# A change to a kernel

A Trainium2 kernel in raw Bass. Each change is traced through the code before it is run; then its result is given, and at the end why.

## The inputs

From the reference program:

~~~python
D_MODEL = 1024
BATCH = 1
SEQ = 512
DEPTH = 2
DEC_BATCH = 8
DEC_SEQ = 1
PAST_LEN = 1024
PAGE_SIZE = 128
SB_HEADS = 8
SB_HEAD_DIM = 64
D_SB = SB_HEADS * SB_HEAD_DIM
Q_BLOCK = 128
SB_BIAS_INIT = -7.0
POOL_WINDOWS = (2, 4, 8, 16)
N_POOL_GROUPS = len(POOL_WINDOWS)
D_POOL = D_MODEL // 2
POOL_GD = D_POOL // N_POOL_GROUPS
POOL_HIST = max(POOL_WINDOWS) - 1
D_CONV = D_MODEL
CONV_WIDTH = 31
CONV_HIST = CONV_WIDTH - 1
N_EXPERT_GROUPS = 4
EXPERTS_PER_GROUP = 4
N_EXPERTS = N_EXPERT_GROUPS * EXPERTS_PER_GROUP
TOP_K_IN_GROUP = 2
D_EXPERT = D_MODEL // 2
D_PLE = 256
N_AB_LAYERS = (DEPTH + 1) // 2
N_C_LAYERS = DEPTH // 2
EPS = 1e-6
kernel_name = 'stickbreak_pool_conformer_hmoe_decoder_step'
~~~

The reference program's inputs, by name, type and shape:

~~~text
x_prompt: float32 [1, 512, 1024]
x_sample: float32 [8, 1, 1024]
p_prompt: float32 [2, 1, 512, 256]
p_sample: float32 [2, 8, 1, 256]
cache_k: float32 [1, 80, 128, 8, 64]
cache_v: float32 [1, 80, 128, 8, 64]
state_pool: float32 [1, 8, 15, 512]
state_conv: float32 [1, 8, 30, 1024]
page_table: int32 [8, 8]
norm_mix: float32 [2, 1024]
norm_ffn: float32 [2, 1024]
norm_final: float32 [1024]
w_in_ab: float32 [1, 1024, 2048]
sb_bias: float32 [1, 8]
w_pool: float32 [1, 4, 128, 128]
pool_scale: float32 [1, 512]
w_out_ab: float32 [1, 1024, 1024]
w_in_c: float32 [1, 1024, 2048]
w_dw: float32 [1, 31, 1024]
b_dw: float32 [1, 1024]
ln_g_c: float32 [1, 1024]
ln_b_c: float32 [1, 1024]
w_out_c: float32 [1, 1024, 1024]
w_rg: float32 [2, 1024, 4]
b_rg: float32 [2, 4]
w_re: float32 [2, 1024, 16]
b_re: float32 [2, 16]
w_gate_e: float32 [2, 16, 1024, 512]
w_up_e: float32 [2, 16, 1024, 512]
w_down_e: float32 [2, 16, 512, 1024]
w_ple: float32 [2, 256, 1024]
w_ple_gate: float32 [2, 1024, 1024]
b_ple_gate: float32 [2, 1024]
g_ple_gate: float32 [2, 1024]
~~~

## The kernel

This version passes the check below. Parts that the changes do not touch are left out, as marked.

~~~python
from contextlib import ExitStack
import concourse.bass as bass
from concourse import mybir
ALU = mybir.AluOpType
ACT = mybir.ActivationFunctionType
F32 = mybir.dt.float32
R32 = mybir.dt.float32r
I32 = mybir.dt.int32
AX = mybir.AxisListType.X
P = 128
D = 1024
KT = D // P
TP, TS = 512, 8
T = TP + TS
HALF = T // 2
RT, NRT = 104, 5
SBH, DH = 8, 64
PAGES, PAGE = 8, 128
KEYS = 8
PIECES = 4
SUB = PAGE // KEYS
N_PHYS = 80
DPOOL, PW = 512, (2, 4, 8, 16)
HIST = 15
CW, CHIST = 31, 30
NG, NPG = 4, 4
NE = NG * NPG
F = 512
FT = F // P
DPLE = 256
EPS = 1e-6
CAP = 128
BLK = 5
EXTRA = (2 * T - 1) // CAP
UNUSED = float(1 << 20)
RING = 6
HU = 2048
NHU = 6 * NE
PAD = 16
CPAD = 30
EARLY = 13
QUADS = 8
CONV_DVE = 4
GATHERS = 3
MULT = 1.0 / D
G_MIX, G_FFN, G_FIN, B_DW, LN_G, LN_B, B_PG, G_PG, P_SC = 0, 16, 32, 40, 48, 56, 64, 80, 96
N_PRM = 100
def unit_plan():
    units = [("w_in_ab", c) for c in (0, 1, 3, 2)]
    units += [("k", b) for b in range(TS)] + [("v", b) for b in range(TS)]
    units += [("w_out_ab", c) for c in range(2)]
    first_expert = []
    for layer in range(2):
        if layer:
            units += [("w_in_c", c) for c in (0, 2, 1, 3)] + [("w_out_c", c) for c in range(2)]
        first_expert.append(len(units))
        units += [("gate", layer, 0), ("up", layer, 0)]
        for e in range(1, NE):
            units += [("gate", layer, e), ("up", layer, e), ("down", layer, e - 1)]
        units += [("down", layer, NE - 1)]
        units += [("w_ple", layer), ("y", layer, 0), ("y", layer, 1), ("w_pg", layer, 0), ("w_pg", layer, 1)]
        units += [("gparts", layer, 0), ("glow", layer), ("gparts", layer, 1)]
    return units, first_expert
UNITS, FIRST_EXPERT = unit_plan()
UNIT = {u: n for n, u in enumerate(UNITS)}
SLOT = [n % RING for n in range(len(UNITS))]
SLOT[0:22] = (0, 1, 2, 3) + (4, 5, 0, 4, 5, 0, 4, 5) + (1, 2, 3, 0, 4, 5, 1, 2) + (3, 0)
def is_cache(u):
    return u[0] in "kv"
def is_rows(u):
    return u[0] in ("y", "gparts", "glow")
def landed_count(n):
    kind = is_cache(UNITS[n])
    return sum(is_cache(UNITS[m]) == kind and not is_rows(UNITS[m]) and SLOT[m] == SLOT[n] for m in range(n + 1))
def unit_before(n):
    return max((m for m in range(n) if SLOT[m] == SLOT[n]), default=None)
def dense_plan():
    order = [("x", i, "dve") for i in (4, 0, 1)] + [("params", 0, "dve")] + [("x", i, "dve") for i in (2, 3)]
    def norm(i):
        order.append(("norm", i, "act"))
    def moe(layer):
# ... lines 82 to 89 stand in the diff
            order.append(("pvalue", (layer, m), "dve"))
            if m >= 3:
                order.append(("combine", (layer, m - 4 if m >= 4 else 4), "dve"))
    def ple(layer):
        order.append(("pgate", (layer, 0), "dve"))
        norm(2 if layer == 0 else 5)
        order.extend(("pgate", (layer, m), "dve") for m in range(1, KT))
    order.append(("q", 0, "dve"))
    norm(0)
    order.append(("qrow", 0, "act"))
    order += [("q", m, "dve") for m in range(1, 4)]
    order += [("k", m, "dve") for m in range(4)] + [("u", 0, "dve")] + [("krow", i, "act") for i in range(3)]
    order += [("u", m, "dve") for m in range(1, 4)] + [("srow", 0, "act"), ("urow", 0, "dve"), ("taps", 0, "dve")]
    order += [("v", i, "act") for i in (0, 2, 1)]
    order += [("poolproj", m, "dve") for m in range(4)] + [("wout", m, "dve") for m in range(KT)]
    moe(0)
    ple(0)
    for m in range(KT):
        order.append(("cg", m, "dve"))
        if not m:
            norm(3)
        order.append(("ca", m, "dve"))
        if not m:
            order += [("chist", i, "dve") for i in range(2)]
    order += [("convp", (CONV_DVE, i), "act") for i in range(2)]
    for m in range(CONV_DVE, KT):
        order += [("convp", (m + 1, i), "act") for i in range(2)] if m + 1 < KT else []
        order += [("conv", m, "act")]
    order += [("mean", 0, "act"), ("var", 0, "act"), ("crow", 0, "act"), ("csrow", 0, "act")]
    order += [("woutc", m, "dve") for m in range(KT)]
    moe(1)
    ple(1)
    norm(6)
    order += [("y", i, "dve" if i % 2 else "act") for i in range(5)]
    jobs, drains = {}, {"act": 0, "dve": 0}
    for n, (name, i, engine) in enumerate(order):
        drains[engine] += 1
        jobs[(name, i)] = (n, engine, drains[engine])
    return jobs
JOBS = dense_plan()
BY_NUMBER = sorted(JOBS.values())
def decoder_step(nc, a, out):
    with ExitStack() as ctx:
        def sb(name, shape, dt=F32):
            return ctx.enter_context(nc.sbuf_tensor(name, shape, dt))
        def sb_parts(name, shape):
            with nc.sbuf_tensor(name, shape, F32) as whole:
                pass
            parts = sb(name + "_parts", shape, R32)
            return whole, parts
        def sem(name):
            return ctx.enter_context(nc.semaphore(name))
        x_rows = [nc.dram_tensor(f"x_rows{i}", (T, D), F32, kind="Internal").ap() for i in range(2)]
        y_rows = [nc.dram_tensor(f"y_rows{i}", (2 * T, D), F32, kind="Internal").ap() for i in range(2)]
        w_rows = [nc.dram_tensor(f"w_rows{i}", (2, T), F32, kind="Internal").ap() for i in range(2)]
        q_rows = nc.dram_tensor("q_rows", (TS, 512), F32, kind="Internal").ap()
        ps = ctx.enter_context(nc.psum_tensor("ps", [P, 8, 512], F32))
        ps_flat = ps[:].rearrange("p a b -> p (a b)")
        def slot(n):
            return ps[:, 2 * (n % 4):2 * (n % 4) + 2, :]
        hT = sb("hT", [P, KT, T])
        xnT, xnT_r = sb_parts("xnT", [P, KT, T])
        slots = [sb_parts(f"ring{i}", [P, 4096]) for i in range(RING)]
        sq = sb("sq", [P, 2, 528])
        rms = sb("rms", [P, T])
        rstd = sb("rstd", [P, T])
        ident = sb("ident", [P, P])
        tri = sb("tri", [P, P])
        before = sb("before", [P, P])
        ones = sb("ones", [P, P])
        prm = sb("prm", [P, N_PRM])
        wdw = sb("wdw", [P, KT, CW])
        wpool = sb("wpool", [P, 4, P])
        eps = sb("eps", [P, 1])
        one = sb("one", [P, 1])
        sbb = sb("sbb", [P, SBH])
        cfix = sb("cfix", [P, 4, 16])
        tab_i = sb("tab_i", [P, 2, NE * BLK], I32)
        idx = sb("idx", [P, 2, 1], I32)
        flag = sb("flag", [1, 1], I32)
        extra = sb("extra", [1, 2, EXTRA], I32)
        wts = sb("wts", [RT, 2, NRT])
# ... lines 172 to 178 left out
        rtok = sb("rtok", [P, 2, NRT])
        part_of = sb("part_of", [P, 1], I32)
        cache_row = sb("cache_row", [P, TS], I32)
        after = sb("after", [P, P])
        fold = sb("fold", [P, 32])
        arena, arena_r = sb_parts("arena", [P, 16100])
# ... lines 185 to 211 left out
        v_tok = ar(NRT, 512)
# ... lines 213 to 224 left out
        k_tok = ar(NRT, 512)
# ... lines 226 to 262 left out
        lg = ar(NRT, 20, rows=RT)
        rs = ar(40, NRT * 4, rows=RT)
        m12 = ar(2 * NRT * NG * NPG, rows=RT).rearrange("p (k i g e) -> p k i g e", k=2, i=NRT, g=NG)
        mt = ar(2 * NRT * NG * NPG, rows=RT).rearrange("p (k i g e) -> p k i g e", k=2, i=NRT, g=NG)
        cnt = ar(NRT, NE, rows=RT)
# ... lines 268 to 270 left out
        vals = ar(2, NRT, rows=RT)
# ... lines 272 to 313 left out
        s_filled = sem("s_filled")
        s_drained = {"act": sem("s_drained_act"), "dve": sem("s_drained_dve")}
        s_dve = sem("s_dve")
# ... lines 317 to 350 left out
        s_yg = [sem(f"s_yg{i}") for i in range(NRT)]
# ... lines 352 to 377 left out
        def drain_wait(eng, name, i):
            n = JOBS[(name, i)][0]
            eng.wait_ge(s_filled, n + 1)
# ... lines 381 to 405 left out
        def used_wait(eng, n):
# ... lines 407 to 416 left out
            else:
# ... lines 418 to 423 left out
                eng.wait_ge(s_filled, JOBS[last][0] + 1)
# ... lines 425 to 543 left out
        def _(pool):
# ... lines 545 to 594 left out
            pool.wait_ge(s_filled, JOBS[("params", 0)][0] + 1)
# ... lines 596 to 644 left out
            for layer in range(2):
# ... lines 646 to 659 left out
                link(pool.iota(vals, [[T, 2], [RT, NRT]], base=1, channel_multiplier=1,
# ... lines 661 to 678 left out
                pool.wait_ge(s_xr, 16 * NRT * (layer + 1))
# ... lines 680 to 728 left out
                if layer == 0:
                    pool.wait_ge(s_filled, JOBS[("combine", (layer, 3))][0] + 1)
# ... lines 731 to 744 left out
                    pool.wait_ge(s_filled, JOBS[("chist", 1)][0] + 1)
# ... lines 746 to 753 left out
        def _(act):
# ... lines 755 to 888 left out
            for layer in range(2):
# ... lines 890 to 899 left out
                norm_factor(rs[:, 21, 0:NRT], s[0:RT, 0, 0:NRT], RT).then_inc(s_drained["act"], 1)
                act.wait_ge(s_drained["act"], JOBS[("norm", i)][2])
                for i in range(NRT):
# ... lines 903 to 907 left out
                for n in range(2):
                    act.wait_ge(s_ri, 2 * layer + n + 1)
                    v = rs[:, 0, :] if n == 0 else rs[:, 1, 0:NRT]
# ... lines 911 to 951 left out
                act.wait_ge(s_filled, JOBS[("rows", (layer, NRT - 1))][0] + 1)
                high_part(0, 0, free=False)
                high_part(1, 0, free=False)
                act.wait_ge(s_filled, JOBS[("table", layer)][0] + 1)
                act.wait_ge(s_xr, 16 * NRT * (layer + 1))
# ... lines 957 to 987 left out
                def gate_high(q):
                    if q == 1:
                        used_wait(act, UNIT[("y", layer, 0)])
                    elif q > 1:
                        act.wait_ge(s_filled, JOBS[("pgate", (layer, 2 * q - 3))][0] + 1)
# ... lines 993 to 1092 left out
        def _(dve):
# ... lines 1094 to 1267 left out
            def pool_projection(m):
                s = ps[:, 0:2, :]
                dve.wait_ge(s_filled, JOBS[("poolproj", m)][0] + 1)
# ... lines 1271 to 1286 left out
                    pool_projection(2)
                sample_out(2 * p + 1)
                if p < 3:
                    stick_lengths(2 * p + 3)
                attend_out(p)
                if p == 2:
                    pool_projection(0)
            dve.wait_ge(s_turned, TS)
            for odd in range(2):
                rows = slice(64 * odd, 64 * odd + 64)
                own = ps_flat[rows, 2816 + odd:3080 + odd].rearrange("p (j x) -> p j x", j=4)[:, :, 0:TS * SBH:SBH]
                ins = v.tensor_copy(xnT[rows, 0:4, TP:T], own)
            ins.then_inc(s_own, 1)
            pool_projection(3)
            def add_to_h(name, i, m):
                s = drain_wait(dve, name, i)
                v.tensor_tensor(two(hT[:, m, :]), two(hT[:, m, :]), halves(s), ALU.add).then_inc(s_drained["dve"], 1)
            def router_weights(layer):
                dve.wait_ge(s_rin, 64 * (layer + 1))
                link(v.memset(wrg, 0.0))
                gains = prm[:, G_FFN + 8 * layer:G_FFN + 8 * layer + KT]
                v.tensor_tensor(wrg[:, :, 0:20], wr, gains.unsqueeze(2).broadcast_to([P, KT, 20]), ALU.mult
                                ).then_inc(s_wrg, 1)
            for m in range(KT):
                add_to_h("wout", m, m)
                if m:
                    add_square(1, m - 1)
                if m == 4:
                    router_weights(0)
            add_square(1, KT - 1)
            for layer in range(2):
                dve.wait_ge(s_rc, layer + 1)
                b4 = lambda t: t.unsqueeze(2).broadcast_to([RT, NRT, 4])
                dve.wait_ge(s_drained["act"], JOBS[("norm", 1 if layer == 0 else 4)][2])
                s = drain_wait(dve, "turned", layer)
                raw = s[0:RT, 0, 0:NRT * 20].rearrange("p (i c) -> p i c", c=20)
                link(v.tensor_tensor(lg, raw, rs[:, 21, 0:NRT].unsqueeze(2).broadcast_to([RT, NRT, 20]),
                                     ALU.mult))
                v.tensor_tensor(lg, lg, br.unsqueeze(1).broadcast_to([RT, NRT, 20]), ALU.add
                                ).then_inc(s_drained["dve"], 1)
                dve.wait_ge(s_drained["dve"], JOBS[("turned", layer)][2])
                gl = lg[:, :, 0:NG]
                r5 = lambda n: rs[:, n, 0:NRT]
                r20 = lambda n: rs[:, n, :].rearrange("p (i c) -> p i c", c=4)
                pr = prio.unsqueeze(1).broadcast_to([RT, NRT, 4])
                def first_max(x, top, hot, t):
                    link(v.tensor_reduce(top, x, AX, ALU.max))
                    link(v.tensor_tensor(t, x, b4(top), ALU.is_equal))
                    link(v.tensor_tensor(t, t, pr, ALU.mult))
                    link(v.tensor_reduce(r5(9), t, AX, ALU.max))
                    link(v.tensor_tensor(hot, t, b4(r5(9)), ALU.is_equal))
                first_max(gl, r5(2), r20(3), r20(4))
                v.tensor_tensor(r20(0), gl, b4(r5(2)), ALU.subtract).then_inc(s_ri, 1)
                goh = r20(3).unsqueeze(3).broadcast_to([RT, NRT, NG, NPG])
                link(v.tensor_tensor(mt[:, 0], lg[:, :, NG:].rearrange("p i (g e) -> p i g e", g=NG), goh, ALU.mult))
                link(v.tensor_reduce(r20(5), mt[:, 0].rearrange("p i g e -> p i e g"), AX, ALU.add))
                first_max(r20(5), r5(6), r20(7), r20(4))
                link(v.scalar_tensor_tensor(r20(8), r20(7), -3e38, r20(5), ALU.mult, ALU.add))
                first_max(r20(8), r5(10), r20(11), r20(4))
                v.tensor_tensor(rs[:, 1, 0:NRT], r5(10), r5(6), ALU.subtract).then_inc(s_ri, 1)
                for mk, hot in ((m12[:, 0], r20(7)), (m12[:, 1], r20(11))):
                    link(v.tensor_tensor(mk, hot.unsqueeze(2).broadcast_to([RT, NRT, NG, NPG]), goh, ALU.mult))
                f16 = lambda t: t.rearrange("p i g e -> p i (g e)")
                v.tensor_tensor(cnt, f16(m12[:, 0]), f16(m12[:, 1]), ALU.add).then_inc(s_cnt, 1)
                s = drain_wait(dve, "rank", layer)
                ten = lambda n: rs[:, n, 0:10]
                both = lambda t: t.rearrange("p k i g e -> p k (i g e)")
                each = lambda t: t.rearrange("p k i g e -> p (k i) (g e)")
                rank80 = s[0:RT, 0, 0:80].unsqueeze(1).broadcast_to([RT, 2, 80])
                link(v.tensor_tensor(both(mt), both(m12), rank80, ALU.mult))
                link(v.tensor_reduce(ten(12), each(mt), AX, ALU.add))
                link(v.tensor_tensor(each(mt), each(m12), io16.unsqueeze(1).broadcast_to([RT, 2 * NRT, NE]), ALU.mult))
                link(v.tensor_reduce(ten(13), each(mt), AX, ALU.add))
                dve.sem_inc(s_drained["dve"], 1)
                link(v.tensor_scalar(ten(14), ten(12), float(CAP), None, ALU.is_ge))
                for n in range(2, BLK):
                    link(v.scalar_tensor_tensor(ten(14), ten(12), float(n * CAP), ten(14), ALU.is_ge, ALU.add))
                link(v.scalar_tensor_tensor(ten(15), ten(14), -float(CAP), ten(12), ALU.mult, ALU.add))
                link(v.scalar_tensor_tensor(ten(16), ten(13), float(BLK), ten(14), ALU.mult, ALU.add))
                link(v.tensor_reduce(rs[:, 17, 0:1], ten(14), AX, ALU.add))
# ... lines 1367 to 1372 stand in the diff
                    some = slice(first, first + 5)
                    v.tensor_tensor(sel_b_r[:, some], sel_b[:, some],
                                    vl[:, some].unsqueeze(2).broadcast_to([RT, 5, NE * BLK]), ALU.mult).then_inc(s_sel, 1)
                dve.wait_ge(s_ro, 2 * layer + 2)
                link(v.tensor_reduce(r5(18), r20(0), AX, ALU.add))
                link(v.reciprocal(r5(18), r5(18)))
                link(v.tensor_scalar(r5(19), rs[:, 1, 0:NRT], 1.0, None, ALU.add))
                link(v.reciprocal(r5(19), r5(19)))
                link(v.tensor_tensor(wts[:, 0, :], r5(18), r5(19), ALU.mult))
                link(v.tensor_tensor(wts[:, 1, :], wts[:, 0, :], rs[:, 1, 0:NRT], ALU.mult))
                s = drain_wait(dve, "table", layer)
                link(v.tensor_scalar(tabf[:, 0, :], s[:, 0, 0:80], 0.0, UNUSED, ALU.is_equal, ALU.mult))
                link(v.scalar_tensor_tensor(tabf[:, 1, :], s[:, 0, 0:80], -1.0, tabf[:, 0, :], ALU.add, ALU.add))
                link(v.tensor_scalar(tabf[:, 2, :], tabf[:, 1, :], float(T), -float(T), ALU.is_ge, ALU.mult))
                v.tensor_tensor(tab_i[:, 0, :], tabf[:, 1, :], tabf[:, 2, :], ALU.add).then_inc(s_rows_of, 1)
                v.tensor_tensor(tabf[:, 0, :], tabf[:, 1, :], tabf[:, 2, :], ALU.add)
                link(v.tensor_scalar(rs[0:1, 20, 0:1], s[0:1, 1, 0:1], 0.5, None, ALU.is_ge))
                link(v.tensor_copy(flag[:], rs[0:1, 20, 0:1]))
                link(v.tensor_copy(tab_i[:, 1, :], tabf[:, 1, :]))
                dve.sem_inc(s_drained["dve"], 1)
                dve.sem_inc(s_tab, 1)
                u0 = FIRST_EXPERT[layer]
                def low_part(hu0, j):
                    dve.wait_ge(s_hi, NHU * layer + hu0 + 1 + 12 * j)
                    at = HU * (hu0 % 2)
                    w = unit(u0 + hu0 // 2)[:, at:at + HU]
                    w_lo = slots[SLOT[u0 + hu0 // 2]][1][:, at:at + HU]
                    v.tensor_tensor(w_lo, w, high[hu0 % 4].bitcast(F32), ALU.subtract).then_inc(s_lo, 1)
                def turn_tokens(e, base=NE * layer):
                    dve.wait_ge(s_xt, base + e + 1)
                    v.tensor_tensor(xgT_lo, ps[:, 6:8, :].rearrange("p a (k c) -> p (a k) c", c=CAP),
                                    xgT_r.bitcast(F32), ALU.subtract).then_inc(s_xtl, 1)
                def hidden(e, base=NE * layer):
                    dve.wait_ge(s_hused, half_units("up", layer, e))
                    dve.wait_ge(s_sil, base + e + 1)
                    v.tensor_tensor(hid, sil, ps[:, 1, :], ALU.mult).then_inc(s_hid, 1)
                def expert_step(e0, j, last=False, base=NE * layer):
                    e, h = e0 + 2 * j, 6 * e0 + 2 if e0 else 4
                    low_part(h, j)
                    low_part(h + 1, j)
                    low_part(h + 2, j)
                    hidden(e)
                    if not e0:
                        turn_tokens(e + 1)
                    low_part(h + 3, j)
                    if e0 and not last:
                        turn_tokens(e + 1)
                        if e0:
                            low_part(h + 4, j)
                            low_part(h + 5, j)
                    dve.wait_ge(s_ht, base + e + 1)
                    v.tensor_tensor(hidT_lo, ps[:, 4, :].rearrange("p (k c) -> p k c", c=CAP),
                                    hidT_r.bitcast(F32), ALU.subtract).then_inc(s_htl, 1)
                for hu in range(3):
                    low_part(hu, 0)
                turn_tokens(0)
                low_part(3, 0)
                expert_step(0, 0)
                by_pass = lambda t: t.rearrange("p (e r) -> p e r", e=NE)
                link(v.tensor_scalar(by_pass(taken[:, 0, :]), by_pass(tabf[0:1, 0, :])[:, :, 1:BLK], UNUSED / 2, None,
                                     ALU.is_lt))
                for k in range(2):
                    link(v.tensor_tensor(beyond[:, k, :, :], beyond[:, k, :, :], by_pass(taken[:, 0, :]), ALU.mult))
                far, n = 1, 0
                while far < NE * (BLK - 1):
                    link(v.tensor_copy(taken[:, 1 - n, 0:far], taken[:, n, 0:far]))
                    link(v.tensor_tensor(taken[:, 1 - n, far:], taken[:, n, far:], taken[:, n, 0:NE * (BLK - 1) - far],
                                         ALU.add))
                    far, n = 2 * far, 1 - n
                wide = [1, EXTRA, NE * (BLK - 1)]
                for k in range(2):
                    link(v.tensor_tensor(pick, taken[:, n, :].unsqueeze(1).broadcast_to(wide),
                                         iot[0:1, 1:EXTRA + 1].unsqueeze(2).broadcast_to(wide), ALU.is_equal))
                    link(v.tensor_tensor(pick, pick, beyond[:, k, :, :].rearrange("p e r -> p (e r)").unsqueeze(1)
                                         .broadcast_to(wide), ALU.mult))
                    link(v.tensor_reduce(picked, pick, AX, ALU.add))
                    link(v.tensor_copy(extra[:, k, :], picked))
                dve.sem_inc(s_tab, 1)
                expert_step(1, 0)
                expert_step(2, 0)
# ... lines 1453 to 1468 left out
                def weigh_second(i):
                    dve.wait_ge(s_ya, NRT * layer + (i + 2 if i < 4 else 1))
# ... lines 1471 to 1609 left out
        def _(pe):
# ... lines 1611 to 1613 left out
            def filled(ins):
                ins.then_inc(s_filled, 1)
            def keep_busy(dst, n):
                for _ in range(n):
                    mm(dst, ones[:], wpool[:, 0:2, :].rearrange("p g d -> p (g d)"), start=True, stop=True)
# ... lines 1619 to 1637 left out
            def channels(name, i, w, n, src=xnT, wait=None, busy=0):
                s = fill_wait(pe, name, i)
                keep_busy(s[:, 0, 0:256], busy)
# ... lines 1641 to 1795 left out
                ins.then_inc(s_pv, 2)
            def sample_values(b):
                n = UNIT[("v", b)]
                unit_wait(pe, n)
                if b:
                    pe.wait_ge(s_vo, b)
                else:
                    pe.wait_ge(s_zw, 2)
                rows = unit(n).rearrange("p (f c) -> p f c", f=KEYS)
                for f in range(KEYS):
                    g = 32 * (f % 4)
                    ins = mm(ps[g:g + SBH, 7, :], zz[:, b, f, :], rows[:, f, :], start=(f < 4), stop=(f >= 4))
                ins.then_inc(s_vused, 1)
            def turn_sample(b):
                pe.wait_ge(s_vo, b + 1)
                for j in range(4):
                    col = 2816 + (j * TS + b) * SBH
                    ins = mm(ps_flat[:, col:col + SBH], vo[:, b % 2, j * P:(j + 1) * P], fold[:, 0:SBH], start=True, stop=True)
                ins.then_inc(s_turned, 1)
            def pool_projection(m):
                if m:
                    pe.wait_ge(s_drained["dve"], JOBS[("poolproj", m - 1)][2])
                else:
                    pe.wait_ge(s_zs, 3 * SBH)
                for half in range(2):
                    ins = mm(ps[:, half, 0:HALF], wpool[:, m, :], up[:, m, PAD + half * HALF:PAD + (half + 1) * HALF],
                             start=True, stop=True)
                filled(ins)
            first_scores(1)
            pe.wait_ge(s_drained["act"], JOBS[("v", 2)][2])
            for p in range(SBH // 2):
                sticks(2 * p)
                if p < 3:
                    last_scores(p + 1)
                else:
                    pool_projection(1)
                if not p:
                    pe.wait_ge(s_drained["act"], JOBS[("v", 1)][2])
                    pe.wait_ge(s_zv, 1)
                    mm(ps[:, 7, 0:TS * SBH], after[:], zr[:, :, 0, :], start=True, stop=True
                       ).then_inc(s_cs, 1)
                sticks(2 * p + 1)
                sample_values(2 * p)
                if p < 2:
                    first_scores(p + 2)
                if p == 3:
                    pool_projection(2)
                    pe.wait_ge(s_dd, SBH)
                    turn_sample(2 * p)
                sample_values(2 * p + 1)
                values(p)
                if p == 2:
                    pool_projection(0)
            turn_sample(SBH - 1)
            pool_projection(3)
            pe.wait_ge(s_ot, 4)
            pe.wait_ge(s_own, 1)
            def mixed_chunk(k):
                return xnT[:, k, :] if k < 4 else pooled[:, k - 4, :]
            for c in range(2):
                n = UNIT[("w_out_ab", c)]
                unit_wait(pe, n)
                for m in range(4):
                    channels("wout", 4 * c + m, w_view(n)[:, :, m * P:(m + 1) * P], KT, src=mixed_chunk,
                             wait=(lambda k: pe.wait_ge(s_drained["dve"], JOBS[("poolproj", 3)][2]) if k == 4 else None)
                             if not c and not m else None)
            for layer in range(2):
                s = fill_wait(pe, "logits", layer)
                pe.wait_ge(s_wrg, layer + 1)
                for first in (0, 4):
                    h_wait(pe, "wout" if layer == 0 else "woutc", first + 3)
                    for half in range(2):
                        for k in range(first, first + 4):
                            g = 32 * (k % 4)
                            ins = mm(s[g:g + 32, half, 0:HALF], wrg[:, k, :], hT[:, k, half * HALF:(half + 1) * HALF],
                                     start=(first == 0), stop=(first == 4))
                filled(ins)
                token_sums(1 if layer == 0 else 4, RT, NRT)
                s = fill_wait(pe, "turned", layer)
                pe.wait_ge(s_drained["act"], JOBS[("logits", layer)][2])
# ... lines 1876 to 1887 stand in the diff
                flat_cnt = cnt.rearrange("p i e -> p (i e)")
                for far in range(NRT):
                    ins = mm(s[0:RT, 0, far * NE:NRT * NE], ones[0:RT, 0:RT] if far else before[0:RT, 0:RT],
# ... lines 1891 to 1898 stand in the diff
                    mm(s[:, 0, 0:NE * BLK], sel_c_r[:, n, :], sel_b_r[:, n, :], start=(n == 0), stop=(n == 9))
                filled(mm(s[0:1, 1, 0:1], ones[0:RT, 0:1], rs[:, 17, 0:1], start=True, stop=True))
                all_drained(pe, "table", layer)
                u0 = FIRST_EXPERT[layer]
                def turn_tokens(e, par, j, base=NE * layer):
                    pe.wait_ge(s_xg[par], 16 * (((NE - 1 - par) // GATHERS + 1) * layer + j + 1))
                    if not isinstance(e, int) or base + e:
                        pe.wait_ge(s_xtl, base + e)
                    for k in range(KT):
                        ins = tr(ps[:, 6 + k // 4, (k % 4) * P:(k % 4 + 1) * P], xg[:, par, k * P:(k + 1) * P], P)
                    ins.then_inc(s_xtf, 1)
                def parts_product(bank, x, x_lo, w, w_lo, start, stop):
                    mm(ps[:, bank, :], x, w, start=start, stop=False)
                    mm(ps[:, bank, :], x, w_lo, start=False, stop=False)
                    return mm(ps[:, bank, :], x_lo, w, start=False, stop=stop)
                def gate_up(e, hu0, j, base=NE * layer):
                    if not isinstance(e, int) or base + e:
                        pe.wait_ge(s_hid, base + e)
                    if isinstance(e, int) and e < 2:
                        keep_busy(ps[:, 0, 0:256], 2)
                    pe.wait_ge(s_xtl, base + e + 1)
                    for hu in range(hu0, hu0 + 4):
                        pe.wait_ge(s_lo, NHU * layer + hu + 1 + 36 * j)
                        hi = high[hu % 4].rearrange("p (k c) -> p k c", c=F)
                        lo = slots[SLOT[u0 + hu // 2]][1][:].rearrange("p (k c) -> p k c", k=KT)
                        for k in range(4):
                            kk = 4 * (hu % 2) + k
                            ins = parts_product((hu - hu0) // 2, xgT_r[:, kk, :], xgT_lo[:, kk, :], hi[:, k, :],
                                                lo[:, kk, :], kk == 0, kk == KT - 1)
                        ins.then_inc(s_hused, 1)
                def turn_hidden(e, base=NE * layer):
                    if not isinstance(e, int) or base + e:
                        pe.wait_ge(s_htl, base + e)
                    if isinstance(e, int) and not e:
                        keep_busy(ps[:, 4, 0:256], 2)
                    pe.wait_ge(s_hid, base + e + 1)
                    for k in range(FT):
                        ins = tr(ps[:, 4, k * P:(k + 1) * P], hid[:, k * P:(k + 1) * P], P)
                    ins.then_inc(s_htf, 1)
                def down(e, hu0, j, base=NE * layer):
                    pe.wait_ge(s_htl, base + e + 1)
                    if not isinstance(e, int) or base + e:
                        pe.wait_ge(s_y, base + e)
                    for hu in range(hu0, hu0 + 2):
                        pe.wait_ge(s_lo, NHU * layer + hu + 1 + 36 * j)
                        hi = high[hu % 4].rearrange("p (k c) -> p k c", c=D)
                        lo = slots[SLOT[u0 + hu // 2]][1][:].rearrange("p (k c) -> p k c", k=FT)
                        for k in range(2):
                            kk = 2 * (hu % 2) + k
                            for b in range(2):
                                cols = slice(b * 512, b * 512 + 512)
                                ins = parts_product(2 + b, hidT_r[:, kk, :], hidT_lo[:, kk, :], hi[:, k, cols],
                                                    lo[:, kk, cols], kk == 0, kk == FT - 1)
                        ins.then_inc(s_hused, 1)
                def expert_step(e0, j, last=False):
                    e = e0 + 6 * j
                    gate_up(e, 6 * e0 - 2, j)
                    if not last:
                        turn_tokens(e + 1, (e0 + 1) % GATHERS, (e0 + 1) // GATHERS + 2 * j)
                    down(e - 1, 6 * e0 + 2, j)
                    turn_hidden(e)
                keep_busy(ps[:, 6, 0:256], 9 if layer else 13)
                turn_tokens(0, 0, 0)
                gate_up(0, 0, 0)
                turn_tokens(1, 1, 0)
                turn_hidden(0)
                expert_step(1, 0)
                expert_step(2, 0)
                with pe.Fori(0, 2) as j:
                    for e0 in range(3, 9):
                        expert_step(e0, j)
                expert_step(15, 0, last=True)
                down(15, NHU - 2, 0)
                pe.wait_ge(s_tab, 2 * layer + 2)
                more = pe.value_load(flag[0:1, 0:1], min_val=0, max_val=1)
                o = ov[layer]
                with pe.If(more > 0):
                    pe.wait_ge(s_y, NE * (layer + 1))
                    pe.wait_ge(s_hused, NHU * (layer + 1))
                    pe.sem_inc(o["eused"], 1)
# ... lines 1979 to 2021 left out
                def turn_rows(i):
                    s = fill_wait(pe, "combine", (layer, i))
                    if i == 3:
                        keep_busy(s[:, 0, 0:256], 2)
                    pe.wait_ge(s_yc, NRT * layer + (i + 2 if i < 4 else 1))
# ... lines 2027 to 2036 left out
                def gate_products(m):
                    s = fill_wait(pe, "pgate", (layer, m))
                    if not m:
                        keep_busy(s[:, 0, 0:256], 2)
# ... lines 2041 to 2095 left out
                def quad_products(m):
# ... lines 2097 to 2108 left out
                    pe.sem_inc(s_filled, 2)
# ... lines 2110 to 2124 left out
                keep_busy(s[:, 0, 0:256], 2)
# ... lines 2126 to 2134 left out
                keep_busy(s[:, 0, 0:256], 2)
# ... lines 2136 to 2142 left out
                pe.sem_inc(s_filled, 1)
# ... lines 2144 to 2200 left out
~~~

## The check

Each version is built for the chip and then run in the instruction-level simulator with its race detector on. The run must end, and the outputs must be finite and agree with the reference within bounds. A version can fail by a data race, a semaphore race, a deadlock, NaN or inf, wrong values, a read of memory that it has not written, or a refusal by the build. The simulator fills memory that was never written with NaN and refuses most reads of bytes that still belong to an earlier tile. The race detector takes semaphore waits and drains, with what follows from them, as order. Queue order serves between TensorE's matmuls and transposes, except in the row-tile case below; on another engine it does not order a compute instruction's write after an earlier compute instruction's read, whatever the distance. It also counts as data races, when nothing orders them, two engines on one PSUM bank and 32-partition quadrant, reads included; two matmuls from different row tiles of one tiling mode into one bank and quadrant; and two Pool instructions in which different Q7 cores both read or both write the same 16 partitions, the cores being counted from each operand's start partition. A wait on an engine's compute instruction covers its earlier compute instructions. Most reads of SBUF or PSUM bytes last written under another tensor's name are refused, padding included.

## Change 1, to the kernel above

~~~diff
--- before.py
+++ after.py
@@ -82,8 +82,9 @@
         order.append(("logits", layer, "act"))
         norm(1 if layer == 0 else 4)
         order.append(("turned", layer, "dve"))
-        order.extend(("rows", (layer, i), "act") for i in range(NRT))
+        order.extend(("rows", (layer, i), "act") for i in range(3))
         order.append(("rank", layer, "dve"))
+        order.extend(("rows", (layer, i), "act") for i in range(3, NRT))
         order.append(("table", layer, "dve"))
         order.extend(("pT", (layer, i), "act") for i in range(2))
         for m in range(KT):
@@ -1367,6 +1368,7 @@
                 vl = vals.rearrange("p k i -> p (k i)")
                 wide = lambda t, n: t.unsqueeze(2).broadcast_to([RT, 10, n])
                 steps_of = lambda n: iot[:, 0:n].unsqueeze(1).broadcast_to([RT, 10, n])
+                dve.wait_ge(s_filled, JOBS[("rows", (layer, NRT - 1))][0] + 1)
                 link(v.tensor_tensor(sel_b, steps_of(NE * BLK), wide(ten(16), NE * BLK), ALU.is_equal))
                 v.tensor_tensor(sel_c_r, steps_of(CAP), wide(ten(15), CAP), ALU.is_equal)
                 for first in (0, 5):
@@ -1876,12 +1878,14 @@
                 for i in range(NRT):
                     ins = mm(s[0:RT, 0, i * 20:i * 20 + 20], lparts[:, i * RT:(i + 1) * RT], fold[:, 0:NG + NE], start=True, stop=True)
                 filled(ins)
-                for i in range(NRT):
+                def turn_block(i):
                     s = fill_wait(pe, "rows", (layer, i))
                     pe.wait_ge(s_hg, KT * (layer + 1))
                     for k in range(KT):
                         ins = tr(s[0:RT, k // 4, (k % 4) * P:(k % 4 + 1) * P], hg[:, k, i * RT:(i + 1) * RT], P)
                     filled(ins)
+                for i in range(3):
+                    turn_block(i)
                 s = fill_wait(pe, "rank", layer)
                 keep_busy(s[:, 0, 0:256], 2)
                 pe.wait_ge(s_cnt, layer + 1)
@@ -1891,8 +1895,10 @@
                              flat_cnt[:, 0:(NRT - far) * NE], start=(far == 0), stop=(far == NRT - 1),
                              skip_group_check=True)
                 filled(ins)
+                for i in range(3, NRT):
+                    turn_block(i)
                 s = fill_wait(pe, "table", layer)
-                keep_busy(s[:, 0, 0:256], 7)
+                keep_busy(s[:, 0, 0:256], 3)
                 for n in range(10):
                     if n % 5 == 0:
                         pe.wait_ge(s_sel, 2 * layer + n // 5 + 1)
~~~

### Trace

1. Hunks in order.
 - Plan: `rows` 3 and 4 move behind `rank`. Job numbers change, and with them the PSUM pair `n % 4`.
 - VectorE: a new `dve.wait_ge(s_filled, JOBS[("rows", (layer, NRT - 1))][0] + 1)` stands before `sel_b`.
 - TensorE: the rows loop becomes `turn_block(i)`, called for 0..2 before `rank`.
 - TensorE: `turn_block` 3 and 4 are called after `rank`; the `table` `keep_busy` count goes from 7 to 3.

2. Numbers. Let `logits` be job n. Then the norm is n+1, `turned` n+2, rows 0..2 n+3..n+5, `rank` n+6 (was n+8), rows 3 and 4 n+7 and n+8 (were n+6 and n+7), `table` n+9 as before. TensorE calls them in exactly this order, with one `filled(...)` each. So `s_filled` reaches n+10 at `table`, and every later job keeps its number.
 Drain counts run per engine. ScalarE still meets logits, norm, rows 0..4; VectorE still meets turned, rank, table. No count in `JOBS` changes.

3. PSUM pairs: does each new occupant follow the drain of the old one? The pair repeats every four jobs.
 - `rank` n+6 follows `turned` n+2. VectorE ends its PSUM read in a linked multiply and increments `s_drained["dve"]` on the next add.
 - Rows 3 (n+7) follows rows 0; rows 4 (n+8) follows rows 1; `table` (n+9) follows rows 2, as before.
 - `pT` 0 (n+10) now follows `rank`, whose last PSUM reader, the `mt` multiply, is linked ahead of `dve.sem_inc(s_drained["dve"], 1)`.
 The body of `fill_wait` is left out, but `BY_NUMBER` is sorted from the same plan and carries engine and count, so a wait for n-4 moves with the plan. `all_drained(pe, "table", layer)` still ends at rows 4 and `table`. No bank is shared by two live jobs through the printed numbering.

4. Is there a deadlock? `rank` waits for `s_cnt >= layer + 1`. VectorE reaches the `cnt` add after `turned`, the norm drain and `s_rc`; in the printed code it waits for no ScalarE result in between, since `s_ro` comes only after `s_sel`. ScalarE sits in its rows loop before its `s_ri` waits. It may now stand at rows 3 while TensorE stands at `rank`, but `cnt` does not need it.
 After `cnt`, TensorE fills `rank`, then rows 3 (rows 0 drained) and rows 4 (rows 1 drained). That brings `s_filled` to n+9 and releases the new VectorE wait. VectorE then supplies `s_sel` at 2·layer+1 and 2·layer+2, and `table` is filled. ScalarE drains rows 3 and 4, serves `s_ri`, and `s_ro` rises. For layer 0 and layer 1 alike, the chain has no backward edge. The drain body of the rows is partly left out; its place before the `s_ri` loop is printed.

5. Which ordering did the old position give? Formerly VectorE's `drain_wait(dve, "rank", layer)` implied all five row blocks had been transposed, so `hg` was fully read. Now it implies only blocks 0..2. If `sel_b`, `sel_c_r` or `sel_b_r` share arena bytes with `hg`, would they race with blocks 3 and 4?
 The new wait asks for n+9, which the last transpose of block 4 provides. All three selectors are written after it, so it closes that case whatever the omitted layout is.

6. What does VectorE write between `rank` and the new wait? `mt`, `ten(12)` to `ten(16)` and `rs[:, 17, 0:1]`. `mt` and `rs` were already written before `cnt` in both versions, while TensorE could still be reading `hg`. `mt[:, 1]` is first written here, however; could that half alone lie over `hg`? `mt` is one `ar(2 * NRT * NG * NPG, ...)` block between `m12` and `cnt`, both written in full before `s_cnt`. An overlap of only the middle half would need a layout that the printed allocations do not suggest, though the arena offsets are left out.

7. Row staging: formerly `rank`'s fill implied rows 0 and 1 drained. Rows 4's fill implies the same now, so `sel_b` onward has the same cover against ScalarE. Before the wait only the step 6 tiles are written.

8. ScalarE's `act.wait_ge(s_filled, ... rows ... + 1)` before `high_part` becomes n+9, still after block 4 and now after `rank` too. No printed Pool wait names rows or rank.

9. Names: `turn_block` has its own `s` and `ins`, so `rank`'s `s` survives until its matmuls; `s` is assigned again for `table`. `layer` is read in the same trip. The transposes keep their `s_hg` wait and operands. `keep_busy` starts and stops each product, and the first `table` matmul starts again with `n == 0`; three instead of seven changes only time.

10. `s_filled` is raised by TensorE in job order, so the new threshold has one meaning; no semaphore race arises.

11. Forecast: a pass. The riskiest access is the selector write against transposes 3 and 4 reading `hg`; the added `dve.wait_ge` closes it. The unseen arena layout around `mt` leaves a small chance of a data race.

Verdict before the run: it passes the check (chance of passing: 88 in 100).

### Result

The version passed the check.

## Why change 1 passed

A near version failed with a data race:

~~~text
RaceCondition: Single-core race (core 0)
WRITE(arena) without proper synchronization with prior op READ(arena) which is PE instruction #747, but this WRITE is only synchronized with PE instructions through #740.
Prior Instruction I-5050 :  PE Matmult out=[dt.float32@ps_set+768:[[4096, 104], [1, 128]]] in=[dt.float32@ident_set:[[128, 128], [1, 128]], dt.float32@arena_set+3432:[[16100, 128], [1, 104]]] start_tensor_calc=True stop_tensor_calc=True is_transpose=True tile_size=(128, 128) tile_position=(0, 0) 
[cut]
~~~

From that version to this one:

~~~diff
--- before.py
+++ after.py
@@ -1369,4 +1369,5 @@
                 wide = lambda t, n: t.unsqueeze(2).broadcast_to([RT, 10, n])
                 steps_of = lambda n: iot[:, 0:n].unsqueeze(1).broadcast_to([RT, 10, n])
+                dve.wait_ge(s_filled, JOBS[("rows", (layer, NRT - 1))][0] + 1)
                 link(v.tensor_tensor(sel_b, steps_of(NE * BLK), wide(ten(16), NE * BLK), ALU.is_equal))
                 v.tensor_tensor(sel_c_r, steps_of(CAP), wide(ten(15), CAP), ALU.is_equal)
~~~

The risk is in VectorE's writes after `rank`. With rows 3 and 4 moved behind `rank`, `drain_wait(dve, "rank", layer)` no longer shows that their transposes have finished reading `hg`. `sel_b`, `sel_c_r` and `sel_b_r` are written after that wait.

The near version lacks only the added `dve.wait_ge(s_filled, JOBS[("rows", (layer, NRT - 1))][0] + 1)`. Its message names a write to `arena` against a TensorE transpose, #747, with TensorE covered only through #740. The output `ps_set+768` is bank 1, column 256, so k = 6. The input offset fits block 3: 3432 = 6·520 + 3·104, if `hg` starts at 0 with rows of T = 520. If `rank` ends at #740, block 3's k = 6 is #747. The writer is cut from the message; it is likely one of the selector writes straight after the added line.

With `logits` as job n, rows 4 is job n+8, so the wait asks for n+9, which is raised when block 4 is filled. The check's rule decides: semaphore waits give order, and a wait on an engine's compute instruction covers its earlier compute instructions. So the wait covers blocks 3 and 4. The pass shows the simulator's order; no chip run is given.

The trace in hindsight. The forecast was right. Step 5 decided it: it named the order lost with the old position and closed it with the added wait.

Step 6 is false in "`mt` and `rs` were already written before `cnt` in both versions" as far as rows 12 to 17 of `rs` go. VectorE writes only rows 0 to 11 before `cnt`; `ten(12)` to `ten(16)` and `rs[:, 17, 0:1]` are first written by it after `rank`, so they deserved the doubt raised for `mt[:, 1]`. "only the middle half" is loose wording: `mt[:, 1]` is the second of two halves, and in the order of the printed allocations it stands between `mt[:, 0]` and `cnt`. The result settles both doubts for the simulator.

Step 6 rested on an unprinted arena layout, while step 5 holds whatever that layout is; step 3 rested on the unprinted bodies of `fill_wait` and `all_drained`.

To carry over. When TensorE reads are moved behind a job whose fill another engine waits for, check which later writes relied on that wait to cover the reads, and that a new wait names the last moved read before the first write that shares their bytes.
